# A change to a kernel

A Trainium2 kernel in raw Bass. Each change is traced through the code before it is run; then its result is given, and at the end why.

## The inputs

From the reference program:

~~~python
D_MODEL = 1024
BATCH = 1
SEQ = 256
DEPTH = 2
POOL_WINDOWS = (2, 4, 8, 16)
POOL_GROUP = D_MODEL // 8
POOL_WIDTH = POOL_GROUP * len(POOL_WINDOWS)
SSM_D_INNER = D_MODEL
SSM_HEAD_DIM = 64
SSM_HEADS = SSM_D_INNER // SSM_HEAD_DIM
SSM_GROUPS = 2
SSM_STATE = 128
SSM_CONV = 4
SSM_CHUNK = 128
SSM_CONV_DIM = SSM_D_INNER + 2 * SSM_GROUPS * SSM_STATE
EVEN_IN = POOL_WIDTH + SSM_D_INNER + SSM_CONV_DIM + SSM_HEADS
EVEN_MIX = POOL_WIDTH + SSM_D_INNER
FOX_HEADS = 8
FOX_HEAD_DIM = 64
FOX_WIDTH = FOX_HEADS * FOX_HEAD_DIM
MLA_HEADS = 8
MLA_NOPE = 64
MLA_ROPE = 32
MLA_V = 64
MLA_Q_RANK = 512
MLA_KV_RANK = 256
ROPE_THETA = 10000.0
ODD_IN = 3 * FOX_WIDTH + FOX_HEADS + MLA_Q_RANK + MLA_KV_RANK + MLA_ROPE
ODD_MIX = FOX_WIDTH + MLA_HEADS * MLA_V
ATTN_BLOCK = 128
D_FF = -(-8 * D_MODEL // (3 * 256)) * 256
DEEPNORM_ALPHA = (2 * DEPTH) ** 0.25
DEEPNORM_BETA = (8 * DEPTH) ** -0.25
N_EVEN = (DEPTH + 1) // 2
N_ODD = DEPTH // 2
LN_EPS = 1e-5
RMS_EPS = 1e-6
def setup_inputs(seed=0):
    out = dict(first_inputs(seed))
    for name, value in second_inputs(seed + 1).items():
        if name != "x":
            out[name + "_2"] = value
    return out
def setup_inputs(seed=0):
    import zlib
    import numpy as np
    out = dict(_drawn_inputs(seed))
    spreads = {}
    factors = {'pool_scale': 3.017,
     'conv_b': 8.0,
     'q_norm_w': 8.0,
     'kv_norm_w': 7.732,
     'norm_gains_2': 4.045}
    for name, (base, spread) in spreads.items():
        noise = np.random.default_rng([zlib.crc32(name.encode()), seed]).standard_normal(out[name].shape)
        drawn = base * np.exp(spread * noise) if base else spread * noise
        out[name] = jnp.asarray(drawn.astype(out[name].dtype))
    for name, factor in factors.items():
        out[name] = (out[name] * factor).astype(out[name].dtype)
    return out
~~~

## The kernel

This version passes the check below. Parts that the changes do not touch are left out, as marked.

~~~python
from contextlib import ExitStack
import numpy as np
import concourse.bass as bass
from concourse import mybir
F32 = mybir.dt.float32
F32R = mybir.dt.float32r
ALU = mybir.AluOpType
ACT = mybir.ActivationFunctionType
P = 128
S = 256
D = 1024
HB = 512
KT = D // P
CH = 2048
HEADS = 16
FOX_H = 8
# ... lines 17 to 31 left out
def shape_constants():
# ... lines 33 to 45 left out
    cos, sin = np.ones((96, S), np.float32), np.zeros((96, S), np.float32)
# ... lines 47 to 57 left out
def build(nc, A, out):
    ctx = ExitStack()
    with ctx:
        def sb(name, shape, dt=F32, stack=ctx):
            return stack.enter_context(nc.sbuf_tensor(name, shape, dt))
        sems = {}
        def sem(name):
            if name not in sems:
                sems[name] = ctx.enter_context(nc.semaphore(name))
            return sems[name]
        with ExitStack() as ring_raw:
            raw03 = sb("raw03", [P, 4, CH], F32, ring_raw)
        lo03 = sb("lo03", [P, 4, CH], F32R)
        hi03 = sb("hi03", [P, 4, CH], F32R)
        x_tok = sb("x_tok", [P, 2, D])
        x_hi = sb("x_hi", [P, KT, S], F32R)
# ... lines 74 to 85 stand in the diff
        rstd = sb("rstd", [P, 4])
        stats = sb("stats", [P, 2, 12])
        moments = sb("moments", [P, 2, 2])
        sumsq = sb("sumsq", [P, 2])
        silu_c = sb("silu_c", [P, KT])
        small = sb("small", [P, 4, S])
# ... lines 92 to 97 left out
        r = r_all[:, :].rearrange("p (k s) -> p k s", k=KT)
        sq = sq_all[:, 0:2 * D].rearrange("p (k s) -> p k s", k=KT)
        r_tok = r_all[:, :].rearrange("p (t d) -> p t d", t=2)
        with ExitStack() as even:
# ... lines 102 to 104 left out
            z_silu = sb("z_silu", [P, KT, S], F32, even)
# ... lines 106 to 113 left out
            state = sb("state", [P, D], F32, even)
# ... lines 115 to 123 left out
        lmat = sq_all[:, 0:2 * D].rearrange("p (h s) -> p h s", h=HEADS)
        with ExitStack() as odd:
            qm = sb("qm", [96, MLA_H, S], F32, odd)
            km = sb("km", [96, MLA_H, S], F32, odd)
            kr = sb("kr", [96, 2, S], F32, odd)
            vm_tok = sb("vm_tok", [P, 2, 512], F32, odd)
            ckv = sb("ckv", [P, 2, S], F32, odd)
# ... lines 131 to 137 stand in the diff
            v_tok = sb("v_tok", [P, 2, 512], F32, odd)
        kr_cos, kr_rot = x_dec[:, 768:1024], kr[:, 1, :]
        relu_s = r[:, 0:6, :].rearrange("p (a b) s -> p a b s", a=3)
        hid_flat = hid[:, :, :, :].rearrange("p a b s -> p (a b s)")
# ... lines 142 to 144 left out
        with ExitStack() as wide:
            with ExitStack() as wide_raw:
                raw45 = sb("raw45", [P, 2, CH], F32, wide_raw)
            lo45 = sb("lo45", [P, 2, CH], F32R, wide)
            hi45 = sb("hi45", [P, 2, CH], F32R, wide)
            modrow = sb("modrow", [P, 6, D], F32, wide)
        ada_acc = modrow[:, :, :].rearrange("p m d -> p (m d)").rearrange("p (b n) -> p b n", b=3)
        ada_raw = (sq_all[:, 0:2 * D], r_all[:, :])
        c_sb = gate_s
        b_sb = small[:, :, :].rearrange("p (a b) s -> p a b s", a=2)
        cv = sq_all[:, 0:2 * 2 * (S + 2)].rearrange("p (a b s) -> p a b s", a=2, b=2)
        cv_acc = sq_all[:, 4 * (S + 2):4 * (S + 2) + 4 * S].rearrange("p (a b s) -> p a b s", a=2, b=2)
        gain_rows = (sq_all[:, 0:D], sq_all[:, D:2 * D], lnrow[:, 0, :], lnrow[:, 1, :])
# ... lines 158 to 160 left out
        ident, triu = cst("ident"), cst("triu")
        def vec(t, c):
            return vecs[:, t, c:c + 1]
        PS = ctx.enter_context(nc.psum_tensor("PS", [P, 8, 512], F32))
# ... lines 165 to 239 left out
        last = [-1, -1, -1, -1, first["even_out"] - 1, first["even_out"] - 1]
# ... lines 241 to 271 left out
        hi_split, lo_split, chunk_used = sem("hi_split"), sem("lo_split"), sem("chunk_used")
# ... lines 273 to 286 left out
        NORM_BANKS = {"qn": (7, 7), "kvn": (7, 7), "ssm": (5, 6)}
# ... lines 288 to 308 left out
        def wait_fill(eng, f):
            if f in MLA_FILLS:
                eng.wait_ge(sem("mla_fill"), MLA_FILLS.index(f) + 1)
            else:
                eng.wait_ge(chunk_used, first["odd"] + {12: 12, 14: 13, 25: 14}.get(f, f + 1))
# ... lines 314 to 333 left out
        def sig_at(name, kind, n):
            return sig(name, kind), EACH[kind] * FAMILIES[family(name, kind)].index(name) + n
# ... lines 336 to 339 left out
        MOD_AT = {4: 0, 5: 1, 7: 2, 8: 3, 10: 4}
        MOD_LAST = 5
        def ada_step(dve, n):
            b, k = n // KT, n % KT
            dve.wait_ge(sem(f"ada_landed{n % 2}"), 16 * (n // 2 + 1))
            if n:
                dve.wait_ge(sem("ada_fma"), n)
            dve.scalar_tensor_tensor(out=ada_acc[:, b, :], in0=ada_raw[n % 2], scalar=silu_c[:, k:k + 1],
                                     in1=ada_acc[:, b, :], op0=ALU.mult, op1=ALU.add).then_inc(sem("ada_fma"), 1)
# ... lines 349 to 364 left out
        def _(sp):
# ... lines 366 to 376 left out
            for h in range(2):
                for n in range(2):
                    sp.wait_ge(*sig_at("postff", "x", 2 * h + n + 1))
# ... lines 380 to 383 left out
        def _(pool):
            def ln_rows(name):
                w, layer = LNS[name]
                for i, part in enumerate("gb"):
                    pool.dma_start(lnrow[:, i, :], A[f"{w}_{part}"][layer:layer + 1, :].to_broadcast([P, D]))\
                        .then_inc(sem("lnrow_landed"), 16)
# ... lines 390 to 392 left out
            for dst, o, n, src in vector_rows[2:]:
                pool.dma_start(dst[o:o + n, :], src).then_inc(sem("rows_landed_pool"), 16)
            pool.memset(ones[:, :], 1.0).then_inc(sem("fixed"), 1)
            with nc.allow_non_contiguous_dma(reason="a few small vectors"):
# ... lines 397 to 399 left out
                for e in range(2):
                    pool.dma_start(d_skip[64 * e:64 * e + 64, :],
                                   A["d_skip"][0:1, e::2].to_broadcast([64, KT])).then_inc(sem("heads_landed"), 16)
# ... lines 403 to 409 left out
            for lv, dst in enumerate((win_a, win_b, win_a, win_b)):
                sh = 1 << lv
                pool.tensor_tensor(dst[:, lv:4, 16:16 + S], src[:, lv:4, 16:16 + S], src[:, lv:4, 16 - sh:16 - sh + S],
                                   ALU.add).then_inc(sem("window"), 1)
                pool.wait_ge(sem("window"), lv + 1)
                src = dst
            for g, w in enumerate((2, 4, 8, 16)):
# ... lines 417 to 423 left out
                pool.tensor_tensor(pool_y[:, g, :], t[:, g, 16:16 + S], u_pad[:, g, 16:16 + S], ALU.subtract)\
                    .then_inc(sem("pool_diff"), 1)
            pool.wait_ge(*sig_at("ln0", "x", 4))
            ln_rows("ln1")
            pool.wait_ge(*sig_at("ln1", "x", 4))
            ln_rows("ln2")
# ... lines 430 to 434 left out
            for q in range(4):
                pool.wait_ge(sem("odd_evac"), 12 + q)
                pool.tensor_tensor(sq[rr, 2 * q:2 * q + 2, :], qm[rr, 2 * q:2 * q + 2, :],
                                   cos.rearrange("p (o s) -> p o s", o=1).to_broadcast([32, 2, S]), ALU.mult)\
                    .then_inc(sem("qm_cos"), 1)
            pool.wait_ge(sem("kr_sum"), 1)
# ... lines 441 to 447 stand in the diff
                .then_inc(sem("ada_bias"), 16)
            for n in range(ADA_N):
                if n >= 2:
                    pool.wait_ge(sem("ada_fma"), n - 1)
                pool.dma_start(ada_raw[n % 2], A["ada_w_2"][0][n % KT * P:(n % KT + 1) * P, n // KT * CH:(n // KT + 1) * CH])\
                    .then_inc(sem(f"ada_landed{n % 2}"), 16)
# ... lines 454 to 460 stand in the diff
        def _(pe):
            def mm3(dst, c, cols, k, hi, lo, start, stop_):
                wh, wl = slot("hi", c)[:, k, cols], slot("lo", c)[:, k, cols]
                pe.matmul(dst, wh, hi, start=start, stop=False, skip_group_check=True)
                pe.matmul(dst, wh, lo, start=False, stop=False, skip_group_check=True)
                return pe.matmul(dst, wl, hi, start=False, stop=stop_, skip_group_check=True)
            def tok3(dst, c, cols, kk, hi, lo, start, stop_):
                wh, wl = slot("hi", c)[:, kk, cols], slot("lo", c)[:, kk, cols]
                pe.matmul(dst, hi, wh, start=start, stop=False, skip_group_check=True)
                pe.matmul(dst, hi, wl, start=False, stop=False, skip_group_check=True)
                return pe.matmul(dst, lo, wh, start=False, stop=stop_, skip_group_check=True)
            def col(c, bank, hi, lo, operand=None, between=None):
# ... lines 473 to 475 left out
                for m in range(0, n, P):
# ... lines 477 to 479 left out
                    for k in range(kt):
                        if operand and m == 0 and k % 2 == 0:
                            pe.wait_ge(operand[0], operand[1] + k // 2 + 1)
                        last = mm3(PS[0:w, bank, (m // P) * S:(m // P) * S + S], c, slice(m, m + w), k,
                                   hi[:, k, :], lo[:, k, :], k == 0, k == kt - 1)
                last.then_inc(chunk_used, 1)
            def half_cols(c, bank, h, name, between=None):
                pe.wait_ge(lo_split, c + 1)
                t = slice(h * P, (h + 1) * P)
                for k in range(KT):
                    if k % 4 == 0:
                        pe.wait_ge(*sig_at(name, "lo", 2 * h + k // 4 + 1))
                    if between and k == KT - 3:
# ... lines 493 to 533 left out
            def turn(name, src, h, ns=(0, 1)):
                for n in ns:
                    pe.wait_ge(*sig_at(name, "x", 2 * h + n + 1))
                    for j in range(4):
                        o = n * HB + j * P
                        last = pe.transpose(PS[:, 2 * h + n, j * P:(j + 1) * P], src[:, h, o:o + P], ident)
                    last.then_inc(sig(name, "turned"), 1)
            def norm_sums(name, t=KT):
                bank = NORM_BANKS[name][0]
                if t == KT:
# ... lines 544 to 547 left out
                for i, (tiles, kind, n, o) in enumerate(parts):
                    pe.wait_ge(*norm(name, kind, n))
                    for k, tile in enumerate(tiles):
                        for j in range(2):
                            last = pe.matmul(PS[:, bank, o + j:o + j + 1], tile[:, j * P:(j + 1) * P], ones[:, 0:1],
                                             start=not started, stop=i == len(parts) - 1 and k == len(tiles) - 1,
                                             skip_group_check=True)
                            started = True
                last.then_inc(sem("norm_var"), 1)
            def norm_bcast(name):
                bank = NORM_BANKS[name][1]
                pe.wait_ge(*norm(name, "rcp", 1))
                for i in range(2):
                    last = pe.matmul(PS[:, bank, i * P:(i + 1) * P], rstd[:, i:i + 1].to_broadcast([P, P]), ident,
# ... lines 562 to 570 stand in the diff
                o, ob = ffn_counts(name)
                def down(i):
                    return at[name, "d", i], hid_hi[:, i % 3, :, :], hid_lo[:, i % 3, :, :]
# ... lines 574 to 579 left out
                for i in range(1, NF):
                    b = 4 + 2 * (i % 2)
                    pe.wait_ge(hid_done, o + i)
                    if name == "ffn1" and i - 1 in MOD_AT:
                        pe.wait_ge(sem("mod_row"), MOD_AT[i - 1] + 1)
# ... lines 585 to 589 left out
                    if name == "ffn1" and i in MOD_AT:
                        pe.wait_ge(hid_done, o + i + 1)
                        mod_sums(MOD_AT[i], 4 + 2 * ((i - 1) % 2))
# ... lines 593 to 684 left out
            def even_y(j):
# ... lines 686 to 691 left out
                for k in range(KT):
                    o = (k % 4) * P
                    for e in range(2):
                        h = 2 * k + e
                        dst = PS[64 * e:64 * e + 64, 4 + k // 4, o:o + P]
# ... lines 697 to 745 left out
            def odd_proj(p):
                bank = odd_free(p) if p > 2 else 6
# ... lines 748 to 757 left out
            def uq(c):
# ... lines 759 to 761 left out
                for h in range(4 * c, 4 * c + 4):
                    bank = odd_free(11 + h // 2) if h % 2 == 0 else bank
# ... lines 764 to 770 left out
            def mla(i):
                f, kind = 15 + i, MLA_ORDER[i]
                bank = odd_free(f)
# ... lines 774 to 789 left out
                else:
                    j = int(kind[1])
                    for k in range(2):
                        xh, xl = ckv_hi[:, k, j * P:(j + 1) * P], ckv_lo[:, k, j * P:(j + 1) * P]
                        pe.matmul(PS[:, bank, :], xh, kv_h[:, k, :, 64:128], start=k == 0, stop=False)
                        pe.matmul(PS[:, bank, :], xh, kv_l[:, k, :, 64:128], start=False, stop=False)
                        last = pe.matmul(PS[:, bank, :], xl, kv_h[:, k, :, 64:128], start=False, stop=k == 1)
# ... lines 797 to 802 left out
                    pe.wait_ge(sem("o_lo"), 2 * q + 2)
                rows_part(first["odd_out"] + q, x_hi[:, 2 * q:2 * q + 2, :], x_lo[:, 2 * q:2 * q + 2, :], kk, q == 0, b0=4)
            def scores(a):
# ... lines 806 to 812 stand in the diff
                    pe.wait_ge(sem("kr_rot"), 1)
# ... lines 814 to 825 stand in the diff
                last.then_inc(sem("scored"), 1)
            def turn_prob(a):
                pe.wait_ge(sem("prob_ready"), 2 * a + 2)
                if a >= 1:
                    pe.wait_ge(sem("prob_t_ready"), a)
                for o in (0, P, 2 * P):
                    last = pe.transpose(PS[:, 2, o:o + P], prob[:, a % 2, o:o + P], ident)
                last.then_inc(sem("prob_turned"), 1)
            def attend(a):
# ... lines 835 to 838 left out
                if a in (0, FOX_H):
                    pe.wait_ge(sem("odd_evac"), 21 if a else 2)
                v, h = (v_tok, a) if a < FOX_H else (vm_tok, a - FOX_H)
                pt = prob_t[:, a % 2, :]
                pe.matmul(PS[64 * e:64 * e + 64, 3, 0:S], v[:, 0, h * 64:h * 64 + 64], pt[:, 0:S], start=True, stop=False,
                          skip_group_check=True)
                pe.matmul(PS[64 * e:64 * e + 64, 3, P:S], v[:, 1, h * 64:h * 64 + 64], pt[:, S:384], start=False, stop=True,
                          skip_group_check=True).then_inc(sem("attended"), 1)
# ... lines 847 to 869 left out
            def sc_bank(f):
                if f < 7:
                    pe.wait_ge(sem(("sc_evac_c", "cx_ready", "sc_evac_b")[f % 3]), f // 6 + 1)
                else:
                    q, part = (f - 4) // 3, (f - 4) % 3
                    pe.wait_ge(sem(("sc_evac_c", "cv_ready", "sc_evac_b")[part]), q if part == 1 else q + 2)
# ... lines 876 to 878 left out
            for q in range(1, 4):
# ... lines 880 to 887 left out
                if q == 1:
                    pe.wait_ge(sem("mod_row"), MOD_LAST + 1)
# ... lines 890 to 908 left out
            def mlp_turn(i, bank):
                pe.wait_ge(sem("mlp_hid"), i + 4)
                turn_hidden(bank, hid[:, i, :, :]).then_inc(sem("mlp_turned"), 1)
# ... lines 912 to 927 left out
        def _(act):
            done = [0]
            preloads = [0]
            def split(upto):
                while done[0] <= min(upto, n_chunks - 1):
                    c = done[0]
                    act.wait_ge(raw_landed[slot_of[c]], landed_at[c])
                    act.activation(split_view("hi", c), split_view("raw", c), ACT.Copy).then_inc(hi_split, 1)
# ... lines 936 to 946 left out
            def norm_std(name, width=D):
# ... lines 948 to 951 left out
            def operand_hi(name, src, dst, gains, t=KT):
                for k in range(t):
                    if k % 2 == 0:
                        act.wait_ge(*norm(name, "scaled", k // 2 + 1))
                    act.activation(dst[:, k, :], src[:, k, :], ACT.Identity, scale=gains(k)).then_inc(sem("norm_hi"), 1)
            def turned_hi(name, h):
                for n in range(2):
                    act.wait_ge(*sig_at(name, "turned", 2 * h + n + 1))
                    act.activation(x_hi[:, 4 * n:4 * n + 4, h * P:(h + 1) * P],
                                   PS[:, 2 * h + n, :].rearrange("p (k s) -> p k s", k=4), ACT.Copy)\
                       .then_inc(sig(name, "hi"), 1)
            def ln_std(name, h):
                act.wait_ge(*sig_at(name, "mv", h + 1))
                act.activation(std[:, h:h + 1], moments[:, h, 1:2], ACT.Sqrt, bias=eps_sb[:, 0:1])\
                   .then_inc(sig(name, "std"), 1)
            def rms_std(name, h, src):
                act.activation(r_tok[:, h, :], src, ACT.Square, accum_out=sumsq[:, h:h + 1]).then_inc(sig(name, "sq"), 1)
                act.wait_ge(*sig_at(name, "sq", h + 1))
                act.activation(std[:, h:h + 1], sumsq[:, h:h + 1], ACT.Sqrt, bias=eps_sb[:, 1:2], scale=1.0 / D)\
                   .then_inc(sig(name, "std"), 1)
            def layer_norm(name, following, then):
                split(first[following] + 1)
                preload(ACT.Sqrt)
                ln_std(name, 0)
                turned_hi(name, 0)
                split(first[following] + 2)
# ... lines 978 to 983 stand in the diff
                   .then_inc(sem("mod_row"), 1)
            def ffn(name):
                silu, hid_done, hi_done = sem("ffn_silu"), sem("ffn_hid"), sem("ffn_hid_hi")
# ... lines 987 to 992 left out
                act.wait_ge(sem("hidden_turned"), 1 + (name == "ffn1"))
                act.activation(hid_hi[:, 0, :, :], bank2(0), ACT.Copy).then_inc(hi_done, 1)
                split(g + 4)
                for i in range(1, NF):
                    g = at[name, "g", i]
                    split(g + 2)
                    act.wait_ge(chunk_used, g + 1)
# ... lines 1000 to 1005 stand in the diff
                        act.wait_ge(chunk_used, at[name, "d", i - 3] + 1)
                    act.activation(hid_hi[:, i % 3, :, :], hid[:, i % 2, :, :], ACT.Copy).then_inc(hi_done, 1)
                    if name == "ffn1" and i in MOD_AT:
                        mod_copy(MOD_AT[i], 4 + 2 * ((i - 1) % 2))
# ... lines 1010 to 1012 left out
            for dst, o, n, src in vector_rows[:2]:
                act.dma_start(dst[o:o + n, :], src).then_inc(sem("rows_landed_act"), 16)
            act.dma_start(const[:, P:], A["consts"][:, P:]).then_inc(sem("const_landed"), 16)
            for b in range(4):
                act.wait_ge(sem("x_turned"), b + 1)
                act.activation(x_hi[:, 2 * b:2 * b + 2, :], bank2(b), ACT.Copy).then_inc(sem("x_hi_ready"), 1)
# ... lines 1019 to 1023 left out
            act.activation(small[0:16, 2, :], small[0:16, 0, :], ACT.Abs).then_inc(sem("dt_act"), 1)
            act.wait_ge(sem("dt_act"), 1)
            act.activation(small[0:16, 2, :], small[0:16, 2, :], ACT.Exp, scale=-1.0).then_inc(sem("dt_act"), 1)
            act.wait_ge(sem("dt_act"), 2)
            act.activation(small[0:16, 2, :], small[0:16, 2, :], ACT.Ln, bias=1.0).then_inc(sem("dt_act"), 1)
# ... lines 1029 to 1031 left out
            def even_proj(p):
                split(base + p + 2)
                act.wait_ge(chunk_used, base + p + 1)
                bank = bank2(4 + p % 4 if p < 7 else 6 + p % 2)
                if p <= 6:
# ... lines 1037 to 1040 left out
                    act.activation(conv_in[:, p % 2, :, 3:3 + S], bank, ACT.Copy).then_inc(sem("even_evac"), 1)
# ... lines 1042 to 1047 left out
                else:
                    act.activation(z_silu[:, 2 * (p - 9):2 * (p - 9) + 2, :], bank, ACT.Silu).then_inc(sem("even_evac"), 1)
            def even_small(_):
                conv_silu(act, 6)
                act.wait_ge(sem("b_turned"), 1)
                act.activation(b_tok[:, :], PS[:, 1, 0:S], ACT.Copy).then_inc(sem("b_tok_ready"), 1)
# ... lines 1054 to 1095 left out
            squares(r, KT, (sem("gated"), 0))
# ... lines 1097 to 1103 left out
            def forget_gate():
# ... lines 1105 to 1107 left out
                act.activation(small[0:8, 1, :], small[0:8, 0, :], ACT.Abs).then_inc(sem("fg_act"), 1)
                act.wait_ge(sem("fg_act"), 1)
                act.activation(small[0:8, 1, :], small[0:8, 1, :], ACT.Exp, scale=-1.0).then_inc(sem("fg_act"), 1)
                act.wait_ge(sem("fg_act"), 2)
                act.activation(small[0:8, 1, :], small[0:8, 1, :], ACT.Ln, bias=1.0).then_inc(sem("fg_act"), 1)
            def odd_proj(p):
                split(base + p + 2)
                wait_fill(act, p)
                bank = bank2(4 + p % 3)
# ... lines 1117 to 1176 left out
            def o_hi(pair):
                act.wait_ge(sem("attended"), 2 * pair + 2)
                act.activation(x_hi[:, pair, :], PS[:, 3, 0:S], ACT.Copy).then_inc(sem("o_hi"), 1)
            def attention(a):
                if a < 16:
                    exps(a)
                if 1 <= a <= 16:
# ... lines 1184 to 1186 left out
                    act.activation(prob_t[:, (a - 1) % 2, :], PS[:, 2, 0:384], ACT.Copy).then_inc(sem("prob_t_ready"), 1)
# ... lines 1188 to 1191 left out
            for i in range(2):
                wait_half(act, base + i, 0)
                act.activation(v_tok[:, 0, i * S:(i + 1) * S], PS[:, 6 + i, 0:S], ACT.Copy).then_inc(sem("v_evac"), 1)
# ... lines 1195 to 1199 left out
            layer_norm("ln2", "ffn1", ACT.Silu)
            ffn("ffn1")
            split(first["sc"] + 1)
            preload(ACT.Sqrt)
            ln_std("ln3", 0)
            split(first["sc"] + 2)
            act.wait_ge(*sig_at("ln3", "x", 2))
            rms_std("pre", 0, x_tok[:, 0, :])
            turned_hi("pre", 0)
            ln_std("ln3", 1)
            act.wait_ge(*sig_at("ln3", "x", 4))
            rms_std("pre", 1, x_tok[:, 1, :])
            turned_hi("pre", 1)
            def sc_hi(q):
# ... lines 1214 to 1216 left out
                act.activation(hid_hi[:, q % 3, :, :], hid[:, q % 2, :, :], ACT.Copy).then_inc(sem("sc_hi"), 1)
            c = at["sc", "c", 0]
            for h in range(2):
                wait_half(act, c, h)
                act.activation(c_sb[:, 0, h, :], PS[:, 4 + 3 * h, 0:256], ACT.Copy).then_inc(sem("sc_evac_c"), 1)
# ... lines 1222 to 1227 stand in the diff
            for q in range(1, 4):
                c = at["sc", "c", q]
                split(c + 3)
# ... lines 1231 to 1235 left out
                act.activation(c_sb[:, q % 2, :, :], bank2(4 + 3 * (q - 1) % 4), ACT.Copy).then_inc(sem("sc_evac_c"), 1)
                if q == 1:
                    mod_copy(MOD_LAST, 0)
# ... lines 1239 to 1243 left out
                act.activation(b_sb[:, q % 2, :, :], bank2(4 + (3 * q - 1) % 4), ACT.Copy).then_inc(sem("sc_evac_b"), 1)
# ... lines 1245 to 1248 left out
            for h in range(2):
# ... lines 1250 to 1254 left out
                act.wait_ge(*sig_at("post", "x", 2 * h + 2))
# ... lines 1256 to 1288 left out
        def _(dve):
# ... lines 1290 to 1298 left out
            def link(ins):
                links[0] += 1
                ins.then_inc(sem("dve_link"), 1)
                dve.wait_ge(sem("dve_link"), links[0])
            def fold_squares(name):
                for q in range(1, 4):
# ... lines 1305 to 1307 left out
                    dve.tensor_tensor(hid[:, 2, :, :], sq[:, 0:2, :] if q == 1 else hid[:, 2, :, :],
                                      sq[:, 2 * q:2 * q + 2, :], ALU.add).then_inc(sem("norm_folded"), 1)
                dve.wait_ge(*norm(name, "folded", 3))
                dve.tensor_tensor(hid[:, 2, 0, :], hid[:, 2, 0, :], hid[:, 2, 1, :], ALU.add).then_inc(sem("norm_folded"), 1)
# ... lines 1312 to 1314 left out
            def scale_pair(name, q, src, dst):
                bank = NORM_BANKS[name][1]
# ... lines 1317 to 1319 left out
            def operand_tail(name, src, full, hi, lo, gains, t=KT):
                n = t // 2
                def low(q):
                    dve.wait_ge(*norm(name, "full", q + 1))
                    dve.wait_ge(*norm(name, "hi", 2 * q + 2))
                    dve.tensor_tensor(lo[:, 2 * q:2 * q + 2, :], full[:, 2 * q:2 * q + 2, :],
                                      hi[:, 2 * q:2 * q + 2, :].bitcast(F32), ALU.subtract).then_inc(sem("norm_lo"), 1)
# ... lines 1327 to 1340 left out
            def ln_sum(name, which, h, b0):
                for n in range(2):
                    wait_acc(dve, which, h, n)
                    dve.scalar_tensor_tensor(out=half(r_tok, h, n), in0=half(x_tok, h, n), scalar=ALPHA,
                                             in1=PS[:, b0 + 2 * h + n, :], op0=ALU.mult, op1=ALU.add).then_inc(sig(name, "r"), 1)
            def ln_rest(name, h):
                for n in range(2):
                    dve.wait_ge(*sig_at(name, "r", 2 * h + n + 1))
                    dve.bn_stats(stats[:, h, 6 * n:6 * n + 6], half(r_tok, h, n)).then_inc(sig(name, "st"), 1)
                dve.wait_ge(*sig_at(name, "st", 2 * h + 2))
                dve.bn_aggr(moments[:, h, :], stats[:, h, :]).then_inc(sig(name, "mv"), 1)
                dve.wait_ge(*sig_at(name, "mv", h + 1))
# ... lines 1353 to 1357 left out
                dve.wait_ge(*sig_at(name, "std", h + 1))
                link(dve.reciprocal(rstd[:, h:h + 1], std[:, h:h + 1]))
                for n in range(2):
                    dve.wait_ge(*sig_at(name, "t", 2 * h + n + 1))
# ... lines 1362 to 1364 left out
            def turned_lo(name, h):
                for n in range(2):
                    dve.wait_ge(*sig_at(name, "hi", 2 * h + n + 1))
                    ks, t = slice(4 * n, 4 * n + 4), slice(h * P, (h + 1) * P)
                    dve.tensor_tensor(x_lo[:, ks, t], PS[:, 2 * h + n, :].rearrange("p (k s) -> p k s", k=4),
                                      x_hi[:, ks, t].bitcast(F32), ALU.subtract).then_inc(sig(name, "lo"), 1)
# ... lines 1371 to 1382 left out
            def modulated(name, h, shift, scale):
                dve.wait_ge(*sig_at(name, "std", h + 1))
                link(dve.reciprocal(rstd[:, h:h + 1], std[:, h:h + 1]))
                for n in range(2):
                    dve.scalar_tensor_tensor(out=half(r_tok, h, n), in0=half(x_tok, h, n), scalar=rstd[:, h:h + 1],
                                             in1=modrow[:, scale, n * HB:(n + 1) * HB], op0=ALU.mult, op1=ALU.mult)\
                       .then_inc(sig(name, "t"), 1)
                for n in range(2):
                    dve.wait_ge(*sig_at(name, "t", 2 * h + n + 1))
                    dve.tensor_tensor(half(r_tok, h, n), half(r_tok, h, n), modrow[:, shift, n * HB:(n + 1) * HB], ALU.add)\
                       .then_inc(sig(name, "x"), 1)
            def add_post(name, which, h, gate):
                for n in range(2):
                    wait_acc(dve, which, h, n)
                dve.wait_ge(*sig_at(name, "std", h + 1))
                link(dve.reciprocal(rstd[:, h:h + 1], std[:, h:h + 1]))
                for n in range(2):
                    dve.scalar_tensor_tensor(out=half(r_tok, h, n), in0=PS[:, 2 * h + n, :], scalar=rstd[:, h:h + 1],
                                             in1=modrow[:, gate, n * HB:(n + 1) * HB], op0=ALU.mult, op1=ALU.mult)\
                       .then_inc(sig(name, "t"), 1)
                for n in range(2):
                    dve.wait_ge(*sig_at(name, "t", 2 * h + n + 1))
                    dve.tensor_tensor(half(x_tok, h, n), half(x_tok, h, n), half(r_tok, h, n), ALU.add)\
                       .then_inc(sig(name, "x"), 1)
            def gained(m, i, plus):
                dve.wait_ge(sem("mod_row"), m + 1)
# ... lines 1409 to 1414 stand in the diff
                for i in range(NF):
                    g = at[name, "g", i]
                    ada = list(range(ADA_N * (i - 1) // 9, ADA_N * i // 9)) if name == "ffn1" and i in ADA_BLOCKS else []
# ... lines 1418 to 1423 left out
                    if i == 0:
                        for h in range(2):
                            wait_half(dve, g + 1, h)
                            dve.wait_ge(silu, o + h + 1)
                            dve.tensor_tensor(hid[:, 0, h, :], gate_s[:, 0, h, :], PS[:, 7 - 2 * h, 0:256], ALU.mult)\
                               .then_inc(hid_done, 1)
# ... lines 1430 to 1435 stand in the diff
                           .then_inc(hid_done, 1)
                    if ada:
                        ada_step(dve, ada.pop(0))
                    dve.wait_ge(sem("ffn_hid_hi"), ob + i + 1)
                    dve.tensor_tensor(hid_lo[:, i % 3, :, :], hid[:, i % 2, :, :] if i else bank2(0),
                                      hid_hi[:, i % 3, :, :].bitcast(F32), ALU.subtract).then_inc(sem("ffn_hid_lo"), 1)
                    if i < NF - 1:
                        split(g + 4)
                    for n in ada:
                        ada_step(dve, n)
# ... lines 1446 to 1451 stand in the diff
            for b in range(4):
                dve.wait_ge(sem("x_turned"), b + 1)
                dve.wait_ge(sem("x_hi_ready"), b + 1)
                dve.tensor_tensor(x_lo[:, 2 * b:2 * b + 2, :], bank2(b), x_hi[:, 2 * b:2 * b + 2, :].bitcast(F32),
                                  ALU.subtract).then_inc(sem("x_lo_ready"), 1)
# ... lines 1457 to 1460 left out
            dve.tensor_scalar(small[0:16, 0, :], PS[0:16, 4, 0:S], head_vec[:, 0:1], None, ALU.add).then_inc(sem("dt_raw"), 1)
# ... lines 1462 to 1469 left out
            link(dve.scalar_tensor_tensor(out=small[0:16, 0, :], in0=small[0:16, 0, :], scalar=0.0, in1=small[0:16, 2, :],
                                          op0=ALU.max, op1=ALU.add))
            dve.tensor_scalar(small[0:16, 1, :], small[0:16, 0, :], head_vec[:, 2:3], -1.0, ALU.mult, ALU.mult)\
               .then_inc(sem("da_ready"), 1)
            dve.wait_ge(sem("vecs_ready"), 1)
            def even_proj(p):
# ... lines 1476 to 1482 left out
                for j in range(4):
                    for q in range(2):
                        w, src, dst = vec(0, 12 * j + t0 + q), conv_in[:, p % 2, q, j:j + S], conv_acc[:, p % 2, q, :]
                        if j == 0:
                            ins = dve.tensor_scalar(dst, src, w, vec(0, 48 + t0 + q), ALU.mult, ALU.add)
                        else:
                            ins = dve.scalar_tensor_tensor(out=dst, in0=src, scalar=w, in1=dst, op0=ALU.mult, op1=ALU.add)
# ... lines 1490 to 1500 left out
            def even_head(j):
                if j == 0:
# ... lines 1503 to 1506 left out
                    dve.tensor_tensor(decay[:, 0, :], neg_acs[:, 0, :], PS[:, 0, 96:112], ALU.add).then_inc(sem("acs_ready"), 1)
# ... lines 1508 to 1525 left out
            def even_bcast(j):
# ... lines 1527 to 1533 left out
                for g in range(2):
# ... lines 1535 to 1537 left out
                    dve.tensor_tensor(lmat[:, 8 * g:8 * g + 8, :], lmat[:, 8 * g:8 * g + 8, :],
                                      cb[:, 2 * j + g:2 * j + g + 1, :].to_broadcast([P, 8, P]), ALU.mult)\
                       .then_inc(sem("lmat_ready"), 1)
                if j:
                    even_pool(0)
                    for g in range(2):
                        dve.wait_ge(sem("eacs_done"), 2 * g + 2)
                        dve.tensor_tensor(e_acs[:, 8 * g:8 * g + 8, :], e_acs[:, 8 * g:8 * g + 8, :],
                                          xbc[:, 10 + g:11 + g, P:S].to_broadcast([P, 8, P]), ALU.mult)\
                           .then_inc(sem("cdec_ready"), 1)
            def even_y(j):
                for k in range(KT):
                    dve.wait_ge(sem("y_done"), 8 * j + 4 * (k // 4) + 4)
                    dve.scalar_tensor_tensor(out=r[:, k, j * P:(j + 1) * P], in0=xbc[:, k, j * P:(j + 1) * P],
                                             scalar=d_skip[:, k:k + 1], in1=PS[:, 4 + k // 4, (k % 4) * P:(k % 4) * P + P],
                                             op0=ALU.mult, op1=ALU.add).then_inc(sem("y_ready"), 1)
            even_proj(1)
            for step, arg in EVEN_STEPS:
                {"proj": even_proj, "small": even_small, "head": even_head, "bcast": even_bcast,
# ... lines 1557 to 1566 left out
            dve.wait_ge(*norm("ssm", "rb", 1))
            operand_tail("ssm", r, sq, x_hi, x_lo, lambda k: vec(1, 4 + k))
            layer_norm("ln0", "even_out", "ffn0")
# ... lines 1570 to 1576 stand in the diff
                if p == 4:
                    dve.wait_ge(sem("fg_act"), 3)
# ... lines 1579 to 1586 stand in the diff
                dve.wait_ge(*norm("qn", "rb", 1))
                operand_tail("qn", cq, r, cq_hi, cq_lo, lambda k: vec(1, 12 + k), 4)
# ... lines 1589 to 1595 left out
            def mla(i):
                f, kind = 15 + i, MLA_ORDER[i]
                sin, scratch = cst("sin", 96)[rr, :], r[rr, 4:6, :]
                if kind == "kr":
                    wait_fill(dve, f)
                    link(dve.tensor_tensor(kr[rr, 1, :], PS[rr, 4 + f % 3, 0:S], sin, ALU.mult))
                    dve.wait_ge(sem("kr_cos"), 1)
                    dve.tensor_tensor(kr_rot[rr, :], kr_cos[rr, :], kr[rr, 1, :], ALU.add).then_inc(sem("kr_sum"), 1)
                elif kind[0] == "q":
# ... lines 1605 to 1609 left out
                    link(dve.tensor_tensor(scratch, bank2(4 + f % 3)[rr],
                                           sin.rearrange("p (o s) -> p o s", o=1).to_broadcast([32, 2, S]), ALU.mult))
                    dve.wait_ge(sem("qm_cos"), q + 1)
                    dve.tensor_tensor(qm[rr, two, :], sq[rr, two, :], scratch, ALU.add).then_inc(sem("qm_rot"), 1)
# ... lines 1614 to 1648 left out
            layer_norm("ln2", "odd_out", "ffn1", b0=4)
            ffn("ffn1")
            split(first["sc"] + 1)
            dve.wait_ge(sem("gained"), 2)
            ln_sum("ln3", "ffn1", 0, 0)
            ln_rest("ln3", 0)
            split(first["sc"] + 2)
            modulated("pre", 0, 0, 1)
            ln_sum("ln3", "ffn1", 1, 0)
            turned_lo("pre", 0)
            ln_rest("ln3", 1)
# ... lines 1660 to 1664 left out
            for h in range(2):
                dve.wait_ge(sem("sc_evac_c"), h + 1)
                wait_half(dve, c + 1, h)
# ... lines 1668 to 1673 stand in the diff
                for j in range(3):
                    for e in range(2):
                        w, src, dst = vec(1, 18 + 8 * j + 2 * q + e), cv[:, i, e, j:j + S], cv_acc[:, i, e, :]
                        if j == 0:
                            ins = dve.tensor_scalar(dst, src, w, None, ALU.mult)
                        else:
                            ins = dve.scalar_tensor_tensor(out=dst, in0=src, scalar=w, in1=dst, op0=ALU.mult, op1=ALU.add)
                    link(ins)
            def sc_low(q):
                dve.wait_ge(sem("sc_hi"), q + 1)
                dve.tensor_tensor(hid_lo[:, q % 3, :, :], hid[:, q % 2, :, :], hid_hi[:, q % 3, :, :].bitcast(F32), ALU.subtract)\
# ... lines 1685 to 1722 left out
            def mlp_low(i):
                dve.wait_ge(sem("mlp_hi"), i + 1)
                dve.tensor_tensor(hid_lo[:, i % 3, :, :], bank2((2, 3, 7)[i]) if i < 3 else hid[:, i % 3, :, :],
                                  hid_hi[:, i % 3, :, :].bitcast(F32), ALU.subtract).then_inc(sem("mlp_lo"), 1)
# ... lines 1727 to 1755 left out
~~~

## The check

Each version is built for the chip and then run in the instruction-level simulator with its race detector on. The run must end, and the outputs must be finite and agree with the reference within bounds. A version can fail by a data race, a semaphore race, a deadlock, NaN or inf, wrong values, a read of memory that it has not written, or a refusal by the build. The simulator fills memory that was never written with NaN and refuses most reads of bytes that still belong to an earlier tile.

## Change 1, to the kernel above

~~~diff
--- before.py
+++ after.py
@@ -74,12 +74,16 @@
         x_lo = sb("x_lo", [P, KT, S], F32R)
         r_all = sb("r", [P, 2 * D])
         sq_all = sb("sq", [P, 2 * D + 8])
-        lnrow = sb("lnrow", [P, 2, D])
+        with ExitStack() as row_views:
+            lnrow = sb("lnrow", [P, 2, D], F32, row_views)
+        mod_part = sb("mod_part", [P, 2, D], F32R)
         const = sb("const", [P, CONST_W])
         vecs = sb("vecs", [P, 3, 64])
         ones = sb("ones", [P, P])
+        ones_r = sb("ones_r", [P, P], F32R)
         d_skip = sb("d_skip_sb", [P, KT])
         head_vec = sb("head_vec", [16, 4])
+        pick = sb("pick", [P, FOX_H], F32R)
         std = sb("std", [P, 2])
         eps_sb = sb("eps_sb", [P, 2])
         table_sb = sb("table_sb", [P, 22])
@@ -131,7 +135,8 @@
             row_max = sb("row_max", [P, 2, 2], F32, odd)
             row_sum = sb("row_sum", [P, 2, 2], F32, odd)
             cq = sb("cq", [P, 4, S], F32, odd)
-            sb("odd_pad", [P, 4 * S], F32, odd)
+            neg_both = sb("neg_both", [P, 384], F32R, odd)
+            sb("odd_pad", [P, 4 * S - 384], F32, odd)
             neg_f = sb("neg_f", [P, S], F32, odd)
             qz = sb("qz", [P, FOX_H, S], F32, odd)
             kf = sb("kf", [P, 4, S], F32, odd)
@@ -441,7 +446,6 @@
             pool.tensor_copy(km[rr, :, :], kr_rot[rr, :].rearrange("p (o s) -> p o s", o=1)
                              .to_broadcast([32, MLA_H, S])).then_inc(sem("kr_rot"), 1)
             pool.wait_ge(*sig_at("ln2", "x", 4))
-            ln_rows("ln3")
             pool.memset(modrow[:, :, :], 0.0).then_inc(sem("ada_zero"), 1)
             pool.wait_ge(sem("ada_zero"), 1)
             pool.dma_start(modrow[0:1, :, :].rearrange("p m d -> p (m d)"), A["ada_b_2"][0:1, :])\
@@ -454,7 +458,10 @@
             pool.wait_ge(sem("ada_fma"), ADA_N)
             gain_row(0)
             gain_row(1)
+            pool.wait_ge(sem("mod_sum"), MOD_LAST)
+            ln_rows("ln3")
             pool.wait_ge(*sig_at("ln3", "x", 4))
+            pool.wait_ge(sem("mod_sum"), MOD_LAST + 1)
             gain_row(2)
             gain_row(3)
         @block.tensor
@@ -562,9 +569,11 @@
                                      start=True, stop=True)
                 last.then_inc(sem("norm_rb"), 1)
             def mod_sums(m, bank):
-                pe.wait_ge(sem("ada_fma"), KT * (m // 2 + 1))
+                pe.wait_ge(sem("mod_low"), m + 1)
                 for n in range(2):
-                    last = pe.matmul(PS[:, bank + n, :], ones[:, :], modrow[:, m, n * HB:(n + 1) * HB], start=True, stop=True)
+                    for part in range(2):
+                        last = pe.matmul(PS[:, bank + n, :], ones_r[:, :], mod_part[:, part, n * HB:(n + 1) * HB],
+                                         start=part == 0, stop=part == 1, skip_group_check=True)
                 last.then_inc(sem("mod_sum"), 1)
             def ffn(name, operand, after, src):
                 hid_done, hid_lo_ok = sem("ffn_hid"), sem("ffn_hid_lo")
@@ -806,7 +815,7 @@
                 if a >= 2:
                     pe.wait_ge(sem("masked"), 2 * (a - 1))
                 if a == 0:
-                    pe.wait_ge(sem("neg_f_ready"), 1)
+                    pe.wait_ge(sem("neg_f_ready"), 2)
                     pe.wait_ge(sem("odd_evac"), 7)
                 if a == FOX_H:
                     pe.wait_ge(sem("odd_evac"), 19)
@@ -814,12 +823,14 @@
                 if a >= FOX_H and a % 2 == 0:
                     pe.wait_ge(sem("qm_rot"), (a - FOX_H) // 2 + 1)
                 b = a % 2
+                if a < FOX_H:
+                    pe.matmul(PS[:, b, 0:384], pick[:, a:a + 1].to_broadcast([P, P]), neg_both[:, :], start=True, stop=False,
+                              skip_group_check=True)
                 for j, kw, o in ((0, P, 0), (1, S, P)):
                     dst = PS[:, b, o:o + kw]
                     qs = slice(j * P, (j + 1) * P)
                     if a < FOX_H:
-                        pe.matmul(dst, qz[:, a, qs], kf[:, a // 2, 0:kw], start=True, stop=False)
-                        last = pe.matmul(dst, ident[:, a:a + 1].to_broadcast([P, P]), neg_f[:, 0:kw], start=False, stop=True)
+                        last = pe.matmul(dst, qz[:, a, qs], kf[:, a // 2, 0:kw], start=False, stop=True, skip_group_check=True)
                     else:
                         h = a - FOX_H
                         last = pe.matmul(dst, qm[:, h, qs], km[:, h, 0:kw], start=True, stop=True)
@@ -978,6 +989,13 @@
                 ln_std(name, 1)
                 preload(then)
                 turned_hi(name, 1)
+            def mod_high(m):
+                act.wait_ge(sem("ada_fma"), KT * (m // 2 + 1))
+                if m:
+                    act.wait_ge(sem("mod_sum"), m)
+                if m == MOD_LAST:
+                    act.wait_ge(*sig_at("ln3", "x", 4))
+                act.activation(mod_part[:, 0, :], modrow[:, m, :], ACT.Copy).then_inc(sem("mod_high"), 1)
             def mod_copy(m, bank):
                 act.wait_ge(sem("mod_sum"), m + 1)
                 act.activation(modrow[:, m, :].rearrange("p (a n) -> p a n", a=2), PS[:, bank:bank + 2, :], ACT.Copy)\
@@ -1000,6 +1018,8 @@
                     if i >= 2:
                         act.wait_ge(hid_done, o + i)
                     act.activation(gate_s[:, i % 2, :, :], bank2(4 + 2 * (i % 2)), ACT.Silu).then_inc(silu, 1)
+                    if name == "ffn1" and i in MOD_AT:
+                        mod_high(MOD_AT[i])
                     split(g + 3)
                     act.wait_ge(hid_done, o + i + 2)
                     if i >= 3:
@@ -1222,6 +1242,7 @@
                 wait_half(act, c + 2, h)
                 act.activation(b_sb[:, 0, h, :], PS[:, 6 - 5 * h, 0:256], ACT.Copy).then_inc(sem("sc_evac_b"), 1)
                 split(c + 3 + h)
+            mod_high(MOD_LAST)
             act.wait_ge(sem("cx_turned"), 1)
             act.wait_ge(sem("cv_pad"), 1)
             act.activation(cv[:, 0, :, 1:1 + S], bank2(2), ACT.Copy).then_inc(sem("cv_turned"), 1)
@@ -1409,6 +1430,10 @@
                 dve.wait_ge(sem("gain_landed"), 32 * (i // 2 + 1))
                 dve.scalar_tensor_tensor(out=modrow[:, m, :], in0=modrow[:, m, :], scalar=plus, in1=gain_rows[i],
                                          op0=ALU.add, op1=ALU.mult).then_inc(sem("gained"), 1)
+            def mod_low(m):
+                dve.wait_ge(sem("mod_high"), m + 1)
+                dve.tensor_tensor(mod_part[:, 1, :], modrow[:, m, :], mod_part[:, 0, :].bitcast(F32), ALU.subtract)\
+                   .then_inc(sem("mod_low"), 1)
             def ffn(name):
                 silu, hid_done = sem("ffn_silu"), sem("ffn_hid")
                 o, ob = ffn_counts(name)
@@ -1430,6 +1455,8 @@
                             split(g + 3 + h)
                     else:
                         split(g + 3)
+                        if name == "ffn1" and i in MOD_AT:
+                            mod_low(MOD_AT[i])
                         dve.wait_ge(silu, o + i + 2)
                         dve.wait_ge(chunk_used, g + 2)
                         dve.tensor_tensor(hid[:, i % 2, :, :], gate_s[:, i % 2, :, :], bank2(5 + 2 * (i % 2)), ALU.mult)\
@@ -1446,6 +1473,7 @@
                     if name == "ffn1" and i == NF - 1:
                         gained(1, 0, 1.0)
                         gained(2, 1, 0.0)
+            dve.memset(ones_r[:, :].bitcast(F32), 1.0)
             dve.memset(eps_sb[:, 0:1], LN_EPS)
             dve.memset(eps_sb[:, 1:2], RMS_EPS).then_inc(sem("eps_set"), 1)
             dve.memset(conv_in[:, :, :, 0:3], 0.0).then_inc(sem("conv_pad"), 1)
@@ -1570,7 +1598,8 @@
             ffn("ffn0")
             layer_norm("ln1", "ffn0", "odd")
             base = first["odd"]
-            dve.memset(neg_f[:, :], 0.0)
+            dve.memset(neg_both[:, :].bitcast(F32), 0.0)
+            dve.tensor_tensor(pick[:, :], ident[:, 0:8], ident[:, 32:40], ALU.add)
             dve.memset(qz[:, :, :], 0.0).then_inc(sem("qz_zero"), 1)
             def odd_proj(p):
                 split(base + p + 2)
@@ -1579,8 +1608,11 @@
                     dve.wait_ge(sem("qz_zero"), 1)
                     link(dve.tensor_scalar(small[0:8, 2, :], small[0:8, 0, :], -1.0, 0.0, ALU.mult, ALU.max))
                     link(dve.tensor_tensor(small[0:8, 3, :], small[0:8, 2, :], small[0:8, 1, :], ALU.add))
-                    dve.tensor_tensor_scan(neg_f[0:8, :], small[0:8, 3, :], small[0:8, 3, :], 0.0, ALU.add, ALU.bypass)\
-                       .then_inc(sem("neg_f_ready"), 1)
+                    link(dve.tensor_tensor_scan(neg_f[0:8, :], small[0:8, 3, :], small[0:8, 3, :], 0.0, ALU.add, ALU.bypass))
+                    for o, n in ((0, P), (P, S)):
+                        link(dve.tensor_copy(neg_both[0:8, o:o + n], neg_f[0:8, 0:n]))
+                        dve.tensor_tensor(neg_both[32:40, o:o + n], neg_f[0:8, 0:n], neg_both[0:8, o:o + n].bitcast(F32),
+                                          ALU.subtract).then_inc(sem("neg_f_ready"), 1)
             def qn_sum(_):
                 inverse_std("qn")
             def qn_out(_):
@@ -1668,6 +1700,7 @@
                 dve.tensor_tensor(hid[:, 2, h, :], c_sb[:, 0, h, :], PS[:, 5 - 5 * h, 0:256], ALU.mult)\
                    .then_inc(sem("cx_ready"), 1)
                 split(c + 3 + h)
+            mod_low(MOD_LAST)
             dve.wait_ge(sem("cv_pad"), 1)
             def short_conv(q):
                 i = q % 2
~~~

### Trace

1. Inventory.
- Allocation: `lnrow` moves into a stack that closes at once. `mod_part` [P,2,D] F32R follows it, then `ones_r` (512 B) and `pick` (32 B).
- Odd stack: `neg_both` [P,384] F32R takes the first 384 words of `odd_pad`, which shrinks to 640.
- Pool: `ln_rows("ln3")` moves behind `mod_sum` 5, and `gain_row(2)` waits for `mod_sum` 6.
- PE `mod_sums`: waits `mod_low`, with two F32R matmuls per bank.
- PE `scores`: waits `neg_f_ready` 2. One bias matmul over 384 columns of bank 0/1 comes first, and the score matmuls accumulate.
- ACT: `mod_high` in the ffn1 loop and once before the `cx_turned` wait.
- DVE: `mod_low` in ffn1 and after the `cx_ready` loop; memsets of `ones_r` and `neg_both`; `pick`; the forget-gate tail.

2. Do `lnrow` and `mod_part` share bytes? `row_views` closes before `mod_part` is allocated, and both take 8 KiB, so they coincide. Before `mod_high(0)`, the readers are ln2's DVE operations. ACT waits `ada_fma` 8, and the FMAs depend on DMAs that Pool issues after `sig_at("ln2", "x", 4)`. The ln2 rows are therefore free.

3. The five ffn1 rows. D_FF is 2816, so NF appears to be 11 blocks of 256. The ADA counts fit 24 steps: `24*i//9` gives 8 after i=3, 16 after i=6 and 24 after i=9. `MOD_AT` asks for 8 at i=4 and 5, 16 at i=7 and 8, and 24 at i=10. Each wait in `mod_high` is met by steps from an earlier DVE iteration, on the assumption that `ADA_BLOCKS` is 1 to 9 (its definition is left out).

4. Do ACT, DVE and PE lock at i=4? ACT does silu, then `mod_high(0)`, then `split(g + 3)`. DVE does `split(g + 3)`, which may need ACT's hi split. ACT gets there because `mod_high(0)` needs nothing new from DVE. DVE then runs `mod_low(0)` and the hid product. PE needs `mod_low` 1 for its sums, while the silu needs gate i from PE. `mod_sums` is printed after the left-out lines 585 to 589, where the loop's bank `b` is presumably filled. Its own bank is 4+2*((i-1)%2), the other pair, already consumed at `hid_done, o + i + 1`. No cycle shows.

5. Reuse of `mod_part`. At m=1, ACT waits `mod_sum` 1, which is PE's last read of both parts. DVE's part 1 write waits `mod_high` 2, hence also after that read. `mod_copy` overwrites modrow row m only after `mod_sum` m+1, which follows `mod_low`, the last reader of the raw row. The same chain holds at m=4.

6. ln3 rows against `mod_part`. Pool waits `mod_sum` 5, so PE has read part m=4 before the DMA writes. `mod_high(5)` waits `sig_at("ln3", "x", 4)`, after the ln3 row reads. `gain_rows[2]` and `[3]` are `lnrow`, loaded after `mod_sum` 6. The Trainium skill's DMA page says a full completion count is what shows data landed; the ln3 reads keep `lnrow_landed` in the same order. Could DVE's `gained(1, 0, 1.0)` at NF-1 starve? Its two gain DMAs precede the new Pool wait.

7. The last row. ACT runs `mod_high(5)` after the b evacuations, and DVE runs `mod_low(5)` after both cx products. PE's call site is left out. Its banks 0 and 1 hold the x half (`5 - 5 * h`) and the b half (`6 - 5 * h`) at h=1, so the sums can only come after those, and both engines reach their new lines by then. ln3 "x" 4 is produced earlier in DVE order. No deadlock follows from printed lines.

8. Arithmetic of the sums. hi plus lo restores the fp32 row up to rounding, and `ones_r` is exactly 1. Per bank, part 0 starts and part 1 accumulates. Banks 4+ and 5+ are separate, so neither start clears the other. `ones_r` is written first on DVE, long before a `mod_low` increment that PE awaits.

9. Scores, a=0. The bias matmul with start=True covers columns 0:384 of bank b and sets their bits. The PSUM page has later matmuls without the flag add where bits are set, so 0:128 and 128:384 both add. The MLA branch keeps its own start. The order against earlier users of the bank is kept, as the new matmul follows the waits at the top of `scores`, as the old first matmul did.

10. Is the selector right? `pick[p,a]` = ident[p,a] + ident[p,32+a] is 1 at p=a and p=32+a. `neg_both` rows 0:8 hold the rounded part, rows 32:40 the remainder, the others 0. The loop (0,128), (128,256) fills 0:128 with `neg_f[0:128]` and 128:384 with `neg_f[0:256]`, as the old `0:kw` operands did. The ident read on DVE follows `x_turned`, which PE made with ident.

11. DVE hazards. The scan is linked, each copy is linked, and each subtract reads after that link. Both inputs start at partition 0 and only the output starts at 32, so the two-quadrant-input hang of the VectorE page does not arise. The memset of `neg_both` precedes the `qz_zero` increment awaited at p==4. PE waits for 2, and the second increment comes from the last subtract. Removing the `neg_f` memset leaves rows 8 and up unwritten, but the printed readers touch 0:8 only.

12. Bytes under `neg_both`. Odd words before it: 2048+2048+512+1024+512+4+4+1024 = 7176, so it spans about 7176 to 7560. If the wide stack has the same base, that lies in `hi45` slot 5 (6144 to 8192). Can a weight chunk be live there? `layer_norm("ln1", "ffn0", "odd")` precedes the memset, so ffn0's matmuls are over. Whether an early odd chunk uses slot 5 is decided in left-out lines 241 to 271. At the end, `row_max` (6144) sits in the same slot and outlives scores(7), so reuse after attention is guarded at least as late. `kr_cos` is `x_dec[:, 768:1024]`; its offset is not printed, and the 640 words of pad remain above `neg_both`.

13. Space grows by about 544 B and the total cannot be formed. The `mod_high` and `mod_low` semaphores are new and the total is not shown.

14. Weighing. No printed line yields a race, a cycle or a wrong sum. The riskiest new access is the early `neg_both` memset in former padding; ffn0's use is closed by `layer_norm("ln1", "ffn0", "odd")`, while an odd chunk in slot 5 stays unseen. The `mod_part` alias is closed by `pool.wait_ge(sem("mod_sum"), MOD_LAST)` and the ln3 wait in `mod_high`. The forecast is a pass, with a data race as the main alternative.

Verdict before the run: it passes the check (chance of passing: 70 in 100).

### Result

The version failed with a data race.

~~~text
RaceCondition: Single-core race (core 0)
WRITE(hi45) without proper synchronization with prior op WRITE(neg_both) which is DVE instruction #254, but this WRITE is only synchronized with DVE instructions through #253.
Prior Instruction I-8999 : DVE Memset out=[dt.float32@neg_both_set:[[384, 128], [1, 384]]] mode=Const constant=0 
Current Instruction I-7786 : ACT Activation wait:S[raw_landed5]>=112 out=[dt.float32r@hi45_set+2048:[[4096, 128], [1, 2048]]] in=[dt.float32@raw45_set+2048:[[4096, 128], [1, 2048]], 0, 1, 0] func=ActivationFunctionType.Copy  update:S[hi_split]++1
~~~

## Trying a fix

Step 12 located the shared bytes but left the live chunk open. The message settles it: ACT fills `hi45` slot 5, after `raw_landed5` reaches 112, with DVE ordered only through #253, and the `neg_both` memset is #254. With the same base, `neg_both` spans about words 7176 to 7560 inside that slot's 6144 to 8192. That chunk is likely an early odd one: the memset follows ln1, and ACT has observed no later DVE work. The line at fault is the allocation carved from `odd_pad`, which kept early-written tensors above word 8192. Delaying the memset would still leave the p==4 copies in the slot. One repair is the full pad again and bytes outside the slots; after `v_tok`, no other tensor moves.

~~~diff
--- before.py
+++ after.py
@@ -136,10 +136,10 @@
             row_sum = sb("row_sum", [P, 2, 2], F32, odd)
             cq = sb("cq", [P, 4, S], F32, odd)
-            neg_both = sb("neg_both", [P, 384], F32R, odd)
-            sb("odd_pad", [P, 4 * S - 384], F32, odd)
+            sb("odd_pad", [P, 4 * S], F32, odd)
             neg_f = sb("neg_f", [P, S], F32, odd)
             qz = sb("qz", [P, FOX_H, S], F32, odd)
             kf = sb("kf", [P, 4, S], F32, odd)
             v_tok = sb("v_tok", [P, 2, 512], F32, odd)
+            neg_both = sb("neg_both", [P, 384], F32R, odd)
         kr_cos, kr_rot = x_dec[:, 768:1024], kr[:, 1, :]
         relu_s = r[:, 0:6, :].rearrange("p (a b) s -> p a b s", a=3)
~~~

`neg_both` moves to about words 12552 to 12936, above slot 5 and under `modrow`, whose first write waits for ln2's x 4, after attention. The odd stack stays below the wide stack's 14336 words, so the space total should not grow. The remaining risks are `kr_cos`, whose `x_dec` offset is left out and could meet the new bytes, and a second fault in the new sums that this race hid. A pass is more likely. Chance of passing: 82 in 100.

The patched version passed the check.

The pass confirms that `neg_both` at about words 12552 to 12936 meets no unordered access in the check, `kr_cos` included, and that the build still fits. It does not show which chunk filled slot 5; "likely an early odd one" rests on left-out lines. The patch cures the overlap without adding order, and gives up only the reuse of the pad. The patched version was not run on a chip. No other place to mend shows.

## Why change 1 failed

The rule comes from the message: two engines' writes to the same bytes need an order between them. Before the change the layout made one unnecessary. The 1024-word `odd_pad` ended at about 8200, so `neg_f` and `qz`, cleared at this same point, lay beyond slot 5. On a chip, the architecture page says engines synchronise only through semaphores, and a memset landing after the split would zero weights (not run).

The trace in hindsight. Step 12 had the right bytes and named an odd chunk as undecided, but the only guard it gave before the memset was "`layer_norm("ln1", "ffn0", "odd")` precedes the memset, so ffn0's matmuls are over". That orders the memset after old readers. It says nothing of the next writer: ACT goes on splitting odd chunks, for one by `split(base + p + 2)` in `odd_proj`, and `split` waits on `raw_landed`, with no printed DVE wait between that and the activation.

The comparison with `row_max` does not help here, since it bears only on reuse after attention, whereas the memset is early.

The pad itself was the evidence. The two buffers behind it, `neg_f` and `qz`, were exactly those the old kernel cleared at this point. Step 12 counted 640 words of pad left above `neg_both` without asking why 1024 stood below `neg_f`. Step 14 again offered the end of ffn0's use, which is true but says nothing of the next fill. It named this memset as the riskiest access and left an odd chunk in slot 5 open, yet it forecast a pass, and that forecast was false.

The patched version passed with the sums, the selector and the score matmuls of the change untouched, so steps 8 to 10 hold in the check.

To carry over. When a buffer moves into padding of a stack whose bytes another stack reuses, work out what the padding kept apart, and check the first early write there against the other engine's next prefetch write as well as against past readers.
